# A change to a kernel

A Trainium2 kernel in raw Bass. Each change is traced through the code before it is run; then its result is given, and at the end why.

## The inputs

From the reference program:

~~~python
D_MODEL = 1024
BATCH = 1
SEQ = 1024
DEPTH = 1
DEC_BATCH = 8
DEC_SEQ = 4
PAST_LEN = 8192
PAGE_SIZE = 128
D_CONV = D_MODEL // 2
D_POOL = D_MODEL - D_CONV
D_MIX = D_CONV + D_POOL
CONV_WIDTH = 31
CONV_CTX = CONV_WIDTH - 1
CONV_HEADS = 8
POOL_WINDOWS = (2, 4, 8, 16)
N_POOL_GROUPS = len(POOL_WINDOWS)
POOL_GROUP = D_POOL // N_POOL_GROUPS
POOL_CTX = max(POOL_WINDOWS) - 1
N_MEM = 256
X_HEADS = 4
X_HEAD_DIM = D_MODEL // X_HEADS
D_FF = 4 * D_MODEL
LN_EPS = 1e-5
DN_ALPHA = (2.0 * DEPTH) ** 0.25
DN_BETA = (8.0 * DEPTH) ** -0.25
kernel_name = "hybrid_conv_pool_xattn_decoder_step"
_drawn_inputs = setup_inputs
def setup_inputs(seed: int = 0) -> dict:
    key = jax.random.key(seed)
    ks = iter(jax.random.split(key, 40))
    nrm = lambda shape, scale: jax.random.normal(next(ks), shape, jnp.float32) * scale
    d_in = 2 * D_CONV + D_POOL
    return {
        "x_prompt": nrm((BATCH, SEQ, D_MODEL), 1.0),
        "x_sample": nrm((DEC_BATCH, DEC_SEQ, D_MODEL), 1.0),
        "mem_prompt": nrm((BATCH, N_MEM, D_MODEL), 1.0),
        "cache_mem_k": nrm((DEPTH, DEC_BATCH, N_MEM, X_HEADS, X_HEAD_DIM), 1.0),
        "cache_mem_v": nrm((DEPTH, DEC_BATCH, N_MEM, X_HEADS, X_HEAD_DIM), DN_BETA),
        "state_conv": nrm((DEPTH, DEC_BATCH, CONV_CTX, D_CONV), 0.5),
        "state_pool": nrm((DEPTH, DEC_BATCH, POOL_CTX, D_POOL), 1.0),
        "w_in": nrm((DEPTH, D_MODEL, d_in), D_MODEL ** -0.5),
        "b_in": nrm((DEPTH, d_in), 0.02),
        "conv_w": nrm((DEPTH, CONV_WIDTH, D_CONV), CONV_WIDTH ** -0.5),
        "conv_b": nrm((DEPTH, D_CONV), 0.02),
        "gn_g": 1.0 + nrm((DEPTH, D_CONV), 0.02),
        "gn_b": nrm((DEPTH, D_CONV), 0.02),
        "pool_w": nrm((DEPTH, N_POOL_GROUPS, POOL_GROUP, POOL_GROUP), POOL_GROUP ** -0.5),
        "pool_scale": 1.0 + nrm((DEPTH, D_POOL), 0.1),
        "w_out": nrm((DEPTH, D_MIX, D_MODEL), D_MIX ** -0.5 * DN_BETA),
        "ln1_g": 1.0 + nrm((DEPTH, D_MODEL), 0.02),
        "ln1_b": nrm((DEPTH, D_MODEL), 0.02),
        "xq_w": nrm((DEPTH, D_MODEL, D_MODEL), D_MODEL ** -0.5),
        "xk_w": nrm((DEPTH, D_MODEL, D_MODEL), D_MODEL ** -0.5),
        "xv_w": nrm((DEPTH, D_MODEL, D_MODEL), D_MODEL ** -0.5 * DN_BETA),
        "xo_w": nrm((DEPTH, D_MODEL, D_MODEL), D_MODEL ** -0.5 * DN_BETA),
        "ln2_g": 1.0 + nrm((DEPTH, D_MODEL), 0.02),
        "ln2_b": nrm((DEPTH, D_MODEL), 0.02),
        "w1": nrm((DEPTH, D_MODEL, D_FF), D_MODEL ** -0.5),
        "b1": nrm((DEPTH, D_FF), 0.02),
        "w2": nrm((DEPTH, D_FF, D_MODEL), D_FF ** -0.5 * DN_BETA),
        "b2": nrm((DEPTH, D_MODEL), 0.02),
        "ln3_g": 1.0 + nrm((DEPTH, D_MODEL), 0.02),
        "ln3_b": nrm((DEPTH, D_MODEL), 0.02),
    }
def setup_inputs(seed=0):
    import zlib
    import numpy as np
    out = dict(_drawn_inputs(seed))
    spreads = {}
    factors = {'b_in': 2.689,
     'conv_b': 6.293,
     'gn_g': 21.4,
     'gn_b': 22.128,
     'ln1_g': 2.729,
     'ln1_b': 2.741,
     'ln2_g': 2.706,
     'ln2_b': 2.747,
     'b1': 4.62,
     'b2': 18.826,
     'ln3_g': 7.581,
     'ln3_b': 8.015,
     'pool_scale': 3.84}
    for name, (base, spread) in spreads.items():
        noise = np.random.default_rng([zlib.crc32(name.encode()), seed]).standard_normal(out[name].shape)
        drawn = base * np.exp(spread * noise) if base else spread * noise
        out[name] = __import__('jax').numpy.asarray(drawn.astype(out[name].dtype))
    for name, factor in factors.items():
        out[name] = (out[name] * factor).astype(out[name].dtype)
    return out
~~~

## The kernel

This version passes the check below. Parts that the changes do not touch are left out, as marked.

~~~python
from contextlib import ExitStack
import concourse.bass as bass
from concourse import mybir
P = 128
D = 1024
NB = D // P
TP = 1024
SB, ST = 8, 4
TS = SB * ST
T = TP + TS
D_CONV = 512
CB = D_CONV // P
PB = 4
TAPS = 31
CTX = TAPS - 1
WINDOWS = (2, 4, 8, 16)
PCTX = 15
NMEM = 256
HEADS = 4
FF = 4096
FFG = 4
GB = FF // P // FFG
ALPHA = 2.0 ** 0.25
# ... lines 24 to 29 stand in the diff
PIECES += [(slice(k, k + 4), *c) for c in CHUNKS[1:] for k in range(0, NB, 4)]
SLAB = NB * P
EXT = TP + CTX
DEXT = ST + CTX
PEXT = TP + PCTX
DPEXT = ST + PCTX
BLK = 2 * T
S_IN, S_K, S_V, S_E1, S_E2, S_XQ, S_XO, S_FF = 0, 12, 20, 28, 32, 36, 44, 54
VALUE, GATE, POOLED = (0, 2, 6, 10), (1, 3, 7, 11), (9, 8, 5, 4)
POOL_BANKS = (2, 5, 0, 3)
MEM_SLABS = S_E1 - S_K
NSLAB = S_FF + FFG * 2 * GB
COLS = {}
_at = 0
for _name, _n in (("conv_w", CB * TAPS), ("b_in", 12), ("conv_b", 4), ("gn_g", 4), ("gn_b", 4), ("pool_scale", 4),
                  ("ln1_g", 8), ("ln1_b", 8), ("ln2_g", 8), ("ln2_b", 8), ("ln3_g", 8), ("ln3_b", 8),
                  ("b1", 32), ("b2", 8), ("ramp", 4 * 16), ("eps", 1), ("half", 62)):
    COLS[_name] = _at
    _at += _n
NPAR = _at
NCONST = 3 * P
CHUNK_OF = [0, 0, 0, 1, 1, 1, 2, 2]
SIX = {b: 1 for b in range(6)}
LN_MEAN = {6: 2, 7: 1}
ROWS = (NB, NB, NB - 1)
SUMMED = (0, 7, 14, 20)
E2_LAST = ((2, "E2L"), (0, "E2M"))
def times(n, banks):
# ... lines 58 to 82 left out
APART = ((26, 27, 28, 29), (27, 28, 29))
# ... lines 84 to 102 left out
STAGES += [("W1", times(2, SIX), (2, 5)), ("UP", {}, ()), ("W1B", times(2, SIX), (2, 5)), ("ST", {}, ()), ("W2", *LINEAR), ("C3", LN_MEAN, ()), ("T3", SIX, ())]
FREED, FILLED = {}, {}
_n, _f = {b: 0 for b in range(8)}, {b: 0 for b in range(8)}
for _name, _uses, _silent in STAGES:
    FREED[_name], FILLED[_name] = dict(_n), dict(_f)
# ... lines 108 to 110 left out
def decoder_step(nc, hidden, xT, memT, slabs, pool_w, params, consts, conv_state, pool_state, dec_kv,
# ... lines 112 to 177 left out
    forms_high = [at(f"form_high{i}", [P, 7, 2, HT], f32r, o) for i, o in enumerate((O_Q, O_XH))]
    forms_low = [at(f"form_low{i}", [P, 7, 2, HT], f32r, o + 14 * HT * 4) for i, o in enumerate((O_Q, O_XH))]
    forms_full = [at(f"form_full{i}", [P, 7, 2, HT], f32, o + 14 * HT * 4) for i, o in enumerate((O_Q, O_XH))]
# ... lines 181 to 282 left out
    def _(sp):
# ... lines 284 to 378 left out
        for j in range(1, 4):
            hidden_out(j)
        for V in range(VU):
            for p in range(2):
                sp.wait_ge(sem("w_form_low"), 7 * V + 6 + p)
                sp.wait_ge(sem("weight_sums"), 4 * (V + 1))
                load(S_UP + 2 * V + 2 + p, p)
            if V == VU - 1:
                forms_in(0)
            pair_out(V)
        for j in range(4, NB):
            sp.wait_ge(split_done, S_FF + j + 1)
            load(S_FB + j - 2, j % 2)
            hidden_out(j)
        for U in range(NU):
            sp.wait_ge(sem("w_form_low"), 7 * VU + (7 * U + 6))
            sp.wait_ge(sem("weight_sums"), 4 * VU + (4 * (U + 1)))
            load(S_ST + U + 2, U % 2)
            if U % UNITS == 0 and U // UNITS + 1 < GROUPS:
                forms_in(U // UNITS + 1)
            if U >= NU - UNITS:
                if U == NU - UNITS:
                    sp.wait_ge(sem("st_done"), 7 * VU + (7 * (NU - UNITS)))
                for j in range(2 * (U - NU + UNITS), min(2 * (U - NU + UNITS) + 2, NB - 1)):
                    last_hidden_in(j)
        sp.wait_ge(sem("sums_joined"), 4 * UNITS)
        sp.wait_ge(sem("forms_in"), 64 * GROUPS + 32 * (NB - 1))
        last_hidden_in(NB - 1)
# ... lines 407 to 418 stand in the diff
            sp.wait_ge(sem("y_by_act"), by_act)
            if by_dve:
                sp.wait_ge(sem("y_by_dve"), by_dve)
            sp.dma_start(yT[:, f, a:z], acc[:, f, a:z]).then_inc(sem("y_out"), 16)
        sp.wait_ge(sem("y_out"), 128)
        sp.wait_ge(sem("k_out"), 16)
        sp.wait_ge(sem("v_out"), 16)
        for i in range(CB):
            sp.wait_ge(sem(f"conv_out{i}"), 32)
        for g in range(PB):
            sp.wait_ge(sem(f"pool_out{g}"), 32)
    @block.gpsimd
    def _(pool):
        high_done = sem("high_done")
        own = Own(pool, "pool_own")
        one = ones[:].broadcast_to([P, SLAB])
        pool.memset(ones[:], 1.0).then_inc(sem("one_set"), 1)
        pool.wait_ge(sem("one_set"), 1)
        def split(n, p, turn, own=0, slots=(wh, wl), freed=None, at=None):
            high, low = slots
            slot = p if at is None else at
            pool.wait_ge(sem(f"raw_in{p}"), 16 * (turn + 1 - own // 4))
            pool.wait_ge(used, n - 1 if freed is None else freed)
            pool.sem_inc(sem("slot_turned"), 1)
            pool.tensor_tensor(high[:, slot, :], raw[:, p, :], one, ALU.mult).then_inc(high_done, 1)
            pool.wait_ge(high_done, n + 1 - S_E1)
            pool.tensor_tensor(low[:, slot, :], raw[:, p, :], high[:, slot, :].bitcast(f32), ALU.subtract).then_inc(split_done, 1)
        def splits(lo, hi):
# ... lines 447 to 546 left out
        for g, wn in enumerate(WINDOWS):
# ... lines 548 to 651 left out
        for c, (a, z) in enumerate(CHUNKS):
# ... lines 653 to 714 left out
                .then_inc(sem("form_low_pool"), 1)
        def w_form_low(U, i):
            f = 7 * U + i
            pool.wait_ge(sem("w_form_high"), 7 * VU + (f + 1))
            pool.tensor_tensor(wl_forms[:, f % 8, :], weight_source(U, i), wh_forms[:, f % 8, :].bitcast(f32), ALU.subtract)\
                .then_inc(sem("w_form_low"), 1)
        for j in range(4, NB):
            if j < 6:
                pool.wait_ge(sem("st_done"), 7 * VU - 2 + 2 * (j - 4))
            split(S_FF + j, j % 2, (S_FB + j - 4) // 2, MEM_SLABS, freed=S_FF + 4 if j < 6 else S_FF + j - 1)
            if j == 6:
                form_low(0, 0)
                form_low(0, 4)
            if j == 7:
                form_low(0, 5)
                form_low(0, 6)
        for U in range(NU):
            G = U // UNITS
            for i in range(7):
                w_form_low(U, i)
                if U % UNITS == 3 and G + 1 < GROUPS and i == 5:
                    form_low(G + 1, 0)
                if U % UNITS == 0 and G and i in (0, 3, 6):
                    form_low(G, 4 + i // 3)
        for j in range(2):
            pool.wait_ge(sem("late_w_high"), j + 1)
            pool.tensor_tensor(wl[:, j, :], raw[:, j, :], wh[:, j, :].bitcast(f32), ALU.subtract).then_inc(split_done, 1)
        for j in range(2, NB):
# ... lines 743 to 755 stand in the diff
        pool.wait_ge(sem("tail_rstd"), 1)
        for i, j in enumerate(BY_POOL):
            pool.wait_ge(sem("tail_centred"), i + 1)
            pool.tensor_tensor(acc[:, j, a:z], acc[:, j, a:z], s3[:, 0, a:z], ALU.mult).then_inc(sem("tail_scaled"), 1)
    @block.tensor
    def _(pe):
        def take(b, n):
            if not (isinstance(n, int) and n == 0):
                pe.wait_ge(free[b], n)
        def product(out, w_high, w_low, x_high, x_low, first, last):
            pe.matmul(out, w_high, x_high, start=first, stop=False)
            pe.matmul(out, w_high, x_low, start=False, stop=False)
            return pe.matmul(out, w_low, x_high, start=False, stop=last)
        def slab_chunk(stage, p, c, i, parts, a, z, ready, signal, slots=(wh, wl), slot=None):
            b = 3 * p + c
            slot = p if slot is None else slot
            take(b, FREED[stage][b] + i)
            for k in range(NB):
                if ready:
                    ready(c, k)
                w = slice(k * P, (k + 1) * P)
                high, low = parts(k, a, z)
                last = product(ps[b][:, 0:z - a], slots[0][:, slot, w], slots[1][:, slot, w], high, low, k == 0, k == NB - 1)
            last.then_inc(signal, 1)
        def slab(stage, n, p, i, parts, chunks=CHUNKS, ready=None, slots=(wh, wl), slot=None):
            pe.wait_ge(split_done, n + 1)
            for c, (a, z) in enumerate(chunks):
                slab_chunk(stage, p, c, i, parts, a, z, ready, used if c == len(chunks) - 1 else full[3 * p + c], slots, slot)
        def pair_by_chunks(stage, n0, ready, i=0, parts=None, slots=(wh, wl), after=None, crossed=False):
            for c, (a, z) in enumerate(CHUNKS):
# ... lines 786 to 798 left out
        def pairs(stage, n0, lo, hi, parts, chunks=CHUNKS, ready=None):
            with pe.Fori(lo, hi) as i:
                for p in range(2):
                    slab(stage, n0 + 2 * i + p, p, i, parts, chunks, ready)
        def x_ready(c, k):
            for i, (f, a, _) in enumerate(PIECES):
# ... lines 805 to 812 left out
        with pe.Fori(0, 4) as i:
            for p in range(2):
                pe.wait_ge(sem("split_half"), 2 * i + p + 1)
                take(3 * p, FREED["K"][3 * p] + i)
# ... lines 817 to 822 left out
        def pool_map(g):
# ... lines 824 to 826 left out
            for c, (a, z) in enumerate(CHUNKS):
                turn, b = divmod(3 * g + c, 4)
                b = POOL_BANKS[b]
                take(b, FREED["PM"][b] + turn)
# ... lines 831 to 836 left out
        for i in range(2):
            for n in range(4):
                p = n % 2
                pe.wait_ge(sem("split_half"), S_V - S_K + 4 * i + n + 1)
                for mt in range(2):
                    b = 3 * mt + i
                    if n == 0:
                        take(b, FREED["V"][b])
# ... lines 845 to 860 left out
        def half_chunk(stage, p, turn, k0, m, c, ready=None, slots=(wh, wl), pivoted=False, block_of=None):
            a, z = CHUNKS[c]
            b = 3 * m + c
            if stage == "E2" and c == 2:
                b, stage = E2_LAST[turn % 2]
                b += 3 * m
                take(b, FREED[stage][b] + turn // 2)
            else:
                take(b, FREED[stage][b] + turn)
# ... lines 870 to 884 left out
        def gn_rows(stage, half):
            take(6, FREED[stage][6])
            for c, (a, z) in enumerate(CHUNKS):
# ... lines 888 to 891 left out
        def gn_spread(stage, c, at_banks, row):
            a, z = CHUNKS[c]
            for i, b in enumerate(at_banks):
                take(b, FREED[stage][b])
            for i, b in enumerate(at_banks):
# ... lines 897 to 928 left out
        def ln_stats(n, c):
# ... lines 930 to 940 left out
            take(c, FREED[f"T{n}"][c])
# ... lines 942 to 954 left out
            take(3 + c, FREED[f"T{n}"][3 + c])
# ... lines 956 to 959 left out
        def out_block(c, turn, m):
# ... lines 961 to 967 left out
            if turn == 0 and m == 1:
                b = 6 + c % 2
                take(b, FREED["C1"][b] + c // 2)
# ... lines 971 to 989 left out
        def scores(t):
            pe.wait_ge(sem("q_low"), CHUNK_OF[t] + 1)
            for h in range(HEADS):
                u = 2 * t + h // 2
                b = SCORE[u % 3]
                if h % 2 == 0:
                    take(b, FREED["ATT"][b] + u // 3)
# ... lines 997 to 1004 left out
        def prob_transposes(i, hh):
            for t in range(2):
                pe.wait_ge(sem("prob_done"), 2 * i + t + 1)
                b = TURNED[t]
                take(b, FREED["ATT"][b] + 2 * i + hh)
# ... lines 1010 to 1013 left out
        def values(i, hh):
            pe.wait_ge(sem("prob_t_low"), 2 * (2 * i + hh) + 2)
            for f in range(4):
                b = VALUES[f // 2]
                if f % 2 == 0:
                    take(b, FREED["ATT"][b] + 2 * i + hh)
# ... lines 1020 to 1030 left out
        def dec_scores(n):
            g, h = divmod(n, HEADS)
            if n == 0:
                pe.wait_ge(sem("dec_q"), HEADS)
                take(DSCORE, FREED["DS"][DSCORE])
# ... lines 1036 to 1042 left out
        def dec_transposes():
            take(DTURNED, FREED["DEC"][DTURNED])
# ... lines 1045 to 1050 left out
        def dec_values(n):
            g, half, mt = n // 4, n // 2 % 2, n % 2
            b = 6 + half
            if mt == 0:
                take(b, FREED["DEC"][b] + g)
# ... lines 1056 to 1062 left out
        def dec_pick(g):
            if g == 0:
                take(DPICK, FREED["DEC"][DPICK])
# ... lines 1066 to 1075 left out
        for c, (a, z) in enumerate(CHUNKS):
# ... lines 1077 to 1103 left out
        def xo_chunk(j, c, b, n, slot, high, low, signal):
            a, z = CHUNKS[c]
            take(b, n)
# ... lines 1107 to 1128 left out
        def pivot_2(lo, hi):
            for c in range(lo, hi):
                a, z = CHUNKS[c]
                stage, b = ("C2", 6 + c) if c < 2 else ("C2L", 2)
                take(b, FREED[stage][b])
# ... lines 1134 to 1174 left out
        def up_product(f):
# ... lines 1176 to 1180 left out
            if f < 4:
                for n in (2 * k, 2 * k + 1):
                    take(n, FREED["UP"][n])
# ... lines 1184 to 1196 left out
            last.then_inc(sem("st_done"), 1)
        for f in range(7 * VU):
            up_product(f)
        pe.wait_ge(sem("up_read"), 5 * VU - 1)
        pairs("W1B", S_FF + 4, 0, 2, x_parts)
        def unit_product(U, i):
            G, f, b = U // UNITS, 7 * U + i, U // UNITS % 2
            if U % UNITS == 0:
                pe.wait_ge(*form_order(i, G))
            pe.wait_ge(sem("w_form_low"), 7 * VU + (f + 1))
            k = f % 4
            if f < 4:
                for n in (2 * k, 2 * k + 1):
                    take(n, FREED["ST"][n])
            else:
                pe.wait_ge(sem("st_added"), f - 3)
            for c in range(2):
                out = ps[2 * k + c][:, 0:HT // 2]
                t = slice(c * HT // 2, (c + 1) * HT // 2)
                for kb in range(2):
                    w = slice(kb * P, (kb + 1) * P)
                    last = product(out, wh_forms[:, f % 8, w], wl_forms[:, f % 8, w], forms_high[b][:, i, kb, t],
                                   forms_low[b][:, i, kb, t], kb == 0, kb == 1)
            last.then_inc(sem("st_done"), 1)
        for U in range(NU):
            for i in range(7):
                unit_product(U, i)
        def hidden_ready(c, k):
# ... lines 1225 to 1231 stand in the diff
                pe.wait_ge(split_done, LATE + j + 1)
            if c == 0 and j < 2:
                pe.wait_ge(sem("st_added"), 7 * NU - 3 + b // 2)
            take(b, FREED["W2"][b] + j // 2)
            for k in range(NB):
                if j == 0:
                    hidden_ready(c, k)
                w = slice(k * P, (k + 1) * P)
# ... lines 1240 to 1246 stand in the diff
                pe.wait_ge(sem("row_summed"), 20 + (SUMMED[c]))
# ... lines 1248 to 1261 stand in the diff
                means = pe.matmul(mean, inv_d, acc[:, NB - 1, a:z], start=False, stop=True)
            means.then_inc(full[c], 1)
            pe.wait_ge(sem("row_squared"), 24 + (NB * (c + 1)))
            if not whole:
                variances = pe.matmul(var, inv_d, s3[:, 3, a:z], start=False, stop=True)
            variances.then_inc(full[3 + c], 1)
# ... lines 1268 to 1277 stand in the diff
        own = Own(act, "act_own")
        def first_high(p):
            act.wait_ge(sem(f"raw_in{p}"), 16)
            act.copy(wh[:, p, :], raw[:, p, :]).then_inc(sem("in_w_high"), 1)
        first_high(0)
        for i, (f, a, z) in enumerate(PIECES):
            if i == 4:
                first_high(1)
            act.wait_ge(sem(f"x_in{i}"), 16)
            act.copy(xh[:, f, a:z], xf[:, f, a:z]).then_inc(sem("x_high"), 1)
        act.wait_ge(sem("mem_in"), 16)
        act.copy(mem[:, 0], memf[:, 1]).then_inc(sem("mem_high"), 1)
        act.wait_ge(sem("const_in"), 32)
        def in_high(n):
            p = n % 2
            act.wait_ge(sem(f"raw_in{p}"), 16 * (n // 2 + 1))
            act.wait_ge(used, n - 1)
            act.copy(wh[:, p, :], raw[:, p, :]).then_inc(sem("in_w_high"), 1)
        def gate_part(i, n, j, func, bias):
            p = n % 2
            for c, (a, z) in enumerate(CHUNKS):
                b = slab_arrived(act, "IN", n, p, c, n // 2)
                act.activation(s[:, j, a:z], ps[b][:, 0:z - a], func, bias=col("b_in", bias)).then_inc(free[b], 1)
        def value(i):
            if i >= 1:
                act.wait_ge(sem("u_done"), 2 * i)
            gate_part(i, VALUE[i], 3, ACT.Identity, i)
        def gate(i):
# ... lines 1306 to 1311 left out
        def pool_inputs(g):
            n = POOLED[g]
            p, turn = n % 2, n // 2
            for c, (a, z) in enumerate(CHUNKS):
# ... lines 1316 to 1335 left out
        def scale_tokens(g):
            act.wait_ge(sem("tokens_read"), PB - g)
            for tokens in (qf[:, CB + g, PCTX:PEXT], pool_dec(g)[:, :, PCTX:DPEXT]):
                act.activation(tokens, tokens, ACT.Copy, scale=float(WINDOWS[g])).then_inc(sem("tokens_scaled"), 1)
# ... lines 1340 to 1346 left out
        def tap_product(i, n, part):
            act.activation(parts[part], qf[:, i, APART[i][n]:APART[i][n] + TP], ACT.Copy,
                           scale=col("conv_w", TAPS * i + APART[i][n])).then_inc(sem("tap_product_k_full"), 1)
# ... lines 1350 to 1403 left out
        def pool_high(g):
# ... lines 1405 to 1407 left out
            for c, (a, z) in enumerate(CHUNKS):
# ... lines 1409 to 1411 left out
                act.activation(q[:, CB + g, 0, a:z], ps[b][:, 0:z - a], ACT.Copy, scale=col("pool_scale", g))\
# ... lines 1413 to 1448 left out
        for c, (a, z) in enumerate(CHUNKS):
            for i, b in enumerate(MEAN_AT[c]):
# ... lines 1451 to 1454 left out
        def gn_outputs(c):
            a, z = CHUNKS[c]
            for i in range(CB + 1):
                if i < CB:
                    b = RSTD_AT[c][i]
                    act.wait_ge(free[b], FREED[f"R{c}"][b] + 1)
                    act.activation(qf[:, i, T + a:T + z], qf[:, i, a:z], ACT.Silu, scale=col("gn_g", i), bias=col("gn_b", i))\
# ... lines 1462 to 1480 left out
        def ln_1():
# ... lines 1482 to 1493 left out
                    act.activation(squares[:, j % 4, a:z] if j else s[:, 1, a:z], xf[:, j, a:z], ACT.Square)\
                        .then_inc(sem("row_squared"), 1)
            mean_square, std, affine = ln_parts(1, s)
            first(0)
            gn_outputs(2)
            square(0, 0, 7)
            first(1)
            square(0, 7, NB)
            for c in (1, 2):
                square(c, 0, 3)
                mean_square(c - 1)
                std(c - 1)
                square(c, 3, 5)
                if c == 1:
                    affine(0, 0)
                    square(c, 5, 7)
                    first(2)
                    square(c, 7, NB)
                    affine(0, 1)
                else:
                    out_high_half(S_XQ + 1)
                    square(c, 5, NB)
                    affine(1, 0)
                    affine(1, 1)
            mean_square(2)
            std(2)
            out_high_half(S_XQ + 2)
# ... lines 1521 to 1537 stand in the diff
                            act.wait_ge(sem("ln_scaled"), 4 * c + 12 * (n - 1) + j // 2 + 1)
                        act.activation(x[:, j, a:z], x[:, j, a:z], ACT.Identity, scale=col(f"ln{n}_g", j),
                                       bias=col(f"ln{n}_b", j)).then_inc(sem("x_norm"), 1)
                    if j > 4 * half and n < 3:
                        act.wait_ge(sem("x_norm"), NB * (3 * (n - 1) + c) + j)
                        act.copy(xh[:, j - 1, a:z], xf[:, j - 1, a:z]).then_inc(sem("x_norm_high"), 1)
            return mean_square, std, affine
        def ln_chunks(n, scr):
            mean_square, std, affine = ln_parts(n, scr)
            def square(j, c):
                a, z = CHUNKS[c]
                act.wait_ge(sem(f"ln_d{j}"), BY_CHUNK[n] + c + 1)
                if j == 7:
                    act.wait_ge(sem("ln_sq6_used"), BY_CHUNK[n] + c + 1)
                act.activation(scr[:, 3, a:z], xf[:, j, a:z], ACT.Square).then_inc(sem(f"ln_sq{j}"), 1)
            def late_square(k):
                a, z = CHUNKS[2]
                act.wait_ge(sem("ln_d_late"), k + 1)
                if k >= 3:
                    act.wait_ge(sem("ln_sq_late_used"), k - 2)
                o = 0 if k % 2 == 0 else a
                out = scr[:, 3, o:o + z - a] if k else scr[:, 1, a:z]
                act.activation(out, xf[:, SECOND[k], a:z], ACT.Square).then_inc(sem("ln_sq_late"), 1)
            square(6, 0)
            square(7, 0)
            square(6, 1)
            mean_square(0)
            std(0)
# ... lines 1566 to 1570 left out
            affine(0, 0)
            affine(0, 1)
# ... lines 1573 to 1575 left out
            affine(1, 0)
# ... lines 1577 to 1579 left out
            affine(1, 1)
# ... lines 1581 to 1584 left out
            affine(2, 0)
            affine(2, 1)
        ln_1()
        with act.Fori(0, 3) as i:
            for p in range(2):
                for c, (a, z) in enumerate(CHUNKS):
                    b = slab_arrived(act, "XQ", S_XQ + 2 * i + p, p, c, i)
                    act.activation(q[:, bass.ds(2 * i + p, 1), 0, a:z], ps[b][:, 0:z - a].unsqueeze(1), ACT.Copy,
                                   scale=SCALE).then_inc(sem("q_high"), 1)
        def last_q_high(c, p):
            a, z = CHUNKS[c]
            b = slab_arrived(act, "XQ", S_XQ + 6 + p, p, c, 3)
            act.activation(q[:, 6 + p, 0, a:z], ps[b][:, 0:z - a], ACT.Copy, scale=SCALE).then_inc(sem("q_high"), 1)
# ... lines 1598 to 1694 left out
        def up_block(j):
            p, stage, turn = j % 2, "W1" if j < 4 else "W1B", j % 4 // 2
            for c, (a, z) in enumerate(CHUNKS):
# ... lines 1698 to 1705 left out
        def sum_begin(*blocks):
            for j in blocks:
                act.activation(acc[:, j, :], xh[:, j, :].bitcast(f32), ACT.Identity, scale=ALPHA, bias=col("b2", j)).then_inc(sem("sum_begun"), 1)
# ... lines 1709 to 1766 left out
                sum_begin(V - 2)
        for j in range(4, NB):
            if j == NB - 1:
                for i in range(4):
                    w_form_high(0, i)
            up_block(j)
            if j == 4:
                act.wait_ge(sem("w_form_low"), 7 * VU)
                act.wait_ge(sem("up_sums"), 7 * VU)
                form_high(0, *FORM_HIGHS)
            if j == 5:
                sum_begin(6, 7)
        for U in range(NU):
            G = U // UNITS
            for i in range(7):
                if U or i >= 4:
                    w_form_high(U, i)
                turn = {(2, 0): 0, (2, 3): 2, (2, 5): 5, (2, 6): 6, (3, 0): 3, (3, 2): 1, (3, 4): 4}.get((U % UNITS, i))
                if turn is not None and G + 1 < GROUPS:
                    form_high(G + 1, turn)
        def late_w_high(j):
            n = LAST + j
            act.wait_ge(sem(f"raw_in{j % 2}"), 16 * (n // 2 + 1 - MEM_SLABS // 4))
            act.wait_ge(sem("st_done"), 7 * VU + (7 * NU if j else 7 * NU - 4))
            if j < 2:
                act.copy(wh[:, j, :], raw[:, j, :]).then_inc(sem("late_w_high"), 1)
                return
            if j >= 6:
# ... lines 1795 to 1801 stand in the diff
                    act.wait_ge(sem("row_added"), 20 + (SUMMED[c] + j - 2))
                act.activation(s3[:, 2 + j % 2 if j else 1, a:z], acc[:, j, a:z], ACT.Square).then_inc(sem("row_squared"), 1)
        mean_square, std, affine = ln_parts(3, s3, acc)
        late_w_high(0)
        late_w_high(1)
        late_w_high(2)
        late_w_high(3)
        late_w_high(4)
        for j in range(3):
            square_3(0, j, j + 1)
            late_w_high(5 + j)
        square_3(0, 3, NB)
        for c in (1, 2):
            square_3(c, 0, 3)
            mean_square(c - 1)
# ... lines 1817 to 1832 stand in the diff
        for j in BY_ACT:
            if j in BY_POOL:
                act.wait_ge(sem("tail_scaled"), BY_POOL.index(j) + 1)
            else:
                act.wait_ge(sem("ln_scaled"), 32 + j // 2 + 1)
            act.activation(acc[:, j, a:z], acc[:, j, a:z], ACT.Identity, scale=col("ln3_g", j), bias=col("ln3_b", j))\
                .then_inc(sem("y_by_act"), 1)
    @block.vector
    def _(dve):
        own = Own(dve, "dve_own")
        stt, tt, ts = dve.scalar_tensor_tensor, dve.tensor_tensor, dve.tensor_scalar
        def first_low(p):
            dve.wait_ge(sem("in_w_high"), p + 1)
            tt(wl[:, p, :], raw[:, p, :], wh[:, p, :].bitcast(f32), ALU.subtract).then_inc(split_done, 1)
        first_low(0)
        for i, (f, a, z) in enumerate(PIECES):
            if i == 4:
                first_low(1)
            dve.wait_ge(sem("x_high"), i + 1)
            tt(xl[:, f, a:z], xf[:, f, a:z], xh[:, f, a:z].bitcast(f32), ALU.subtract).then_inc(sem("x_low"), 1)
        dve.wait_ge(sem("mem_high"), 1)
        tt(mem[:, 1], memf[:, 1], mem[:, 0].bitcast(f32), ALU.subtract).then_inc(sem("mem_low"), 1)
        dve.wait_ge(sem("const_in"), 32)
        dve.wait_ge(sem("pad_done"), 2)
        def tap(i, k):
            u, w = qf[:, i, k:k + TP], col("conv_w", TAPS * i + k)
            if k == 0:
                dve.wait_ge(sem("u_done"), 2 * (i + 1))
# ... lines 1861 to 1884 left out
        def mix_low(g):
            for c, (a, z) in enumerate(CHUNKS):
# ... lines 1887 to 1895 left out
        def e1_join(j, *chunks):
            dve.wait_ge(sem("x_restored"), j + 1)
            for c in chunks:
# ... lines 1899 to 1907 left out
        def gn_centre(c):
            a, z = CHUNKS[c]
            for i, b in enumerate(MEAN_AT[c]):
                dve.wait_ge(full[b], FILLED[f"M{c}"][b] + 1)
                tt(qf[:, i, a:z], qf[:, i, a:z], ps[b][:, 0:z - a], ALU.subtract).then_inc(free[b], 1)
        def gn_scale(c):
            a, z = CHUNKS[c]
            for i, b in enumerate(RSTD_AT[c]):
# ... lines 1916 to 1927 left out
        conv(CB - 1, 29, 30)
        mix_low(2)
        conv(CB - 1, 30)
        mix_low(3)
        e1_join(0, 0, 1, 2)
        e1_join(1, 0, 1, 2)
        gn_centre(0)
        e1_join(2, 0, 1)
        gn_centre(1)
        e1_join(2, 2)
        e1_join(3, 0)
        gn_centre(2)
        e1_join(3, 1, 2)
        row = slice(0, CHUNKS[0][1])
        dve.wait_ge(free[6], FREED["GV"][6] + 1)
        dve.reciprocal(s[:, 0, row], s[:, 0, row]).then_inc(sem("gn_rstd"), 1)
        e1_join(4, 0, 1, 2)
        gn_scale(0)
        e1_join(5, 0, 1, 2)
        gn_low(0, 0)
        gn_low(0, 1)
        e1_join(6, 0)
        gn_low(0, 2)
        e1_join(6, 1)
        gn_low(0, 3)
        e1_join(6, 2)
        gn_scale(1)
        e1_join(7, 0, 1)
# ... lines 1956 to 1964 stand in the diff
                    dve.wait_ge(sem("ln_d_late"), NB)
                elif n == 1:
                    dve.wait_ge(sem("row_joined"), NB * (c + 1))
                elif n == 3:
                    dve.wait_ge(sem("row_joined"), 24 + (NB * (c + 1)))
                else:
                    dve.wait_ge(sem("ln_d7"), BY_CHUNK[n] + c + 1)
# ... lines 1972 to 1978 stand in the diff
                if h == 0:
                    own.done(ins)
                else:
# ... lines 1982 to 1992 stand in the diff
                if h == 1:
                    dve.wait_ge(sem("ln_scaled"), 12 * (n - 1) + 4 * (c + 1))
                    dve.sem_inc(free[3 + c], 1)
            return variance, centre, invert, scale
        def ln_last(n, scr, join, late):
            def shifted(j, c):
                a, z = CHUNKS[c]
                join(j, c, a, z)
                tt(xf[:, j, a:z], xf[:, j, a:z], scr[:, 2, a:z], ALU.subtract).then_inc(sem(f"ln_d{j}"), 1)
                if j == 6:
                    dve.wait_ge(sem("ln_d6"), BY_CHUNK[n] + c + 1)
                    own.link(tt(scr[:, 0, a:z], scr[:, 0, a:z], xf[:, j, a:z], ALU.add))
            variance, centre, invert, scale = norm_parts(n, scr)
            shifted(6, 0)
            shifted(7, 0)
            shifted(6, 1)
            variance(0)
            centre(0, 0)
            invert(0)
            scale(0, 0)
            shifted(7, 1)
            centre(0, 1)
            scale(0, 1)
            join_late, shift_late = late
            join_late(0)
            variance(1)
            centre(1, 0)
            join_late(1)
# ... lines 2021 to 2023 left out
            scale(1, 0)
# ... lines 2025 to 2027 left out
            scale(1, 1)
# ... lines 2029 to 2035 left out
            scale(2, 0)
            scale(2, 1)
        def ln_1():
            variance, centre, invert, scale = norm_parts(1, s)
# ... lines 2040 to 2100 left out
            scale(0, 0)
# ... lines 2102 to 2106 left out
            scale(0, 1)
# ... lines 2108 to 2114 left out
            scale(1, 0)
            centre(1, 1)
            scale(1, 1)
# ... lines 2118 to 2120 left out
            scale(2, 0)
            centre(2, 1)
            scale(2, 1)
# ... lines 2124 to 2127 left out
        with dve.Fori(0, 3) as i:
            for p in range(2):
                for c, (a, z) in enumerate(CHUNKS):
# ... lines 2131 to 2358 left out
        def up_weight_sums(V):
# ... lines 2360 to 2367 left out
            for k, (out, x, y, op) in enumerate(((t1, b12, b11, ALU.subtract), (b12, b22, b12, ALU.subtract), (t2, b12, b11, ALU.add),
# ... lines 2369 to 2428 left out
        for j in range(4, NB):
            if j == NB - 1:
                unit_weight_sums(1, 0, 1, 2, 3)
            if j == 4:
                form_sums(0, 2, 3, 1, 4)
            if j == 5:
                form_low(0, BY_DVE_FORMS[0])
            block_low(j)
            for b in ((), (6,), (7,), ())[j - 4]:
                sum_set(b)
            if j == 6:
                form_low(0, BY_DVE_FORMS[1])
                form_low(0, BY_DVE_FORMS[2])
                unit_weight_sums(0, 0, 1, 2, 3)
        for U in range(NU):
            G, r = divmod(U, UNITS)
            for i in range(7):
                add_product(U, i)
                if U + 2 < NU and i in (3, 4, 5):
                    unit_weight_sums(U + 2, *((0, 1), (2,), (3,))[i - 3])
                if G + 1 < GROUPS:
                    turn = {(1, 1): 2, (1, 6): 3, (2, 1): 1, (2, 2): 4}.get((r, i))
                    if turn is not None:
                        form_sums(G + 1, turn)
                    turn = {(2, 6): 2, (3, 1): 1, (3, 6): 3}.get((r, i))
                    if turn is not None:
                        form_low(G + 1, turn)
                elif i < 3:
# ... lines 2457 to 2463 stand in the diff
            b = slab_arrived(dve, "W2", LATE + j, j % 2, c, j // 2)
            tt(acc[:, j, a:z], acc[:, j, a:z], ps[b][:, 0:z - a], ALU.add).then_inc(free[b], 1)
            dve.wait_ge(free[b], FREED["W2"][b] + j // 2 + 1)
            if j == 0:
                dve.sem_inc(sem("ln3_first"), 1)
                return
            if j == 1:
                dve.wait_ge(full[6 + c % 2], FILLED["C3"][6 + c % 2] + c // 2 + 1)
            for i in ((0, 1) if j == 1 else (j,)):
                tt(acc[:, i, a:z], acc[:, i, a:z], pivot, ALU.subtract).then_inc(sem("row_joined"), 1)
            dve.wait_ge(sem("row_joined"), 24 + (NB * c + j + 1))
            if j < ROWS[c]:
                if j > 1:
                    dve.wait_ge(sem("row_summed"), 20 + (SUMMED[c] + j - 1))
                tt(total if j < ROWS[c] - 1 else s3[:, 0, a:z], total if j > 1 else acc[:, 0, a:z], acc[:, j, a:z], ALU.add)\
                    .then_inc(sem("row_summed"), 1)
            if j == NB - 1:
                dve.wait_ge(sem("row_summed"), 20 + (SUMMED[c + 1]))
                dve.sem_inc(free[6 + c % 2], 1)
        def blocks_3(c, lo, hi):
            for j in range(lo, hi):
                block_3(c, j)
                if c == 0 and j >= UNITS:
# ... lines 2487 to 2494 stand in the diff
            blocks_3(c, 4, 5)
            scale(c - 1, 0)
# ... lines 2497 to 2505 stand in the diff
        own.done(tt(acc[:, 0:n, a:z], acc[:, 0:n, a:z], over_blocks(ps[2][:, 0:z - a], n), ALU.subtract))
        invert(2)
        dve.sem_inc(sem("tail_inverted"), 1)
        dve.wait_ge(sem("tail_rstd"), 1)
        for j in range(0, n, 2):
            x2 = acc[:, j:j + 2, a:z]
            tt(x2, x2, over_blocks(ps[5][:, 0:z - a], 2), ALU.mult).then_inc(sem("ln_scaled"), 1)
        for j in BY_DVE:
            dve.wait_ge(sem("ln_scaled"), 32 + j // 2 + 1)
            ts(acc[:, j, a:z], acc[:, j, a:z], col("ln3_g", j), col("ln3_b", j), ALU.mult, ALU.add).then_inc(sem("y_by_dve"), 1)
    ctx.close()
def kernel(x_prompt, x_sample, mem_prompt, cache_mem_k, cache_mem_v, state_conv, state_pool,
           w_in, b_in, conv_w, conv_b, gn_g, gn_b, pool_w, pool_scale, w_out,
           ln1_g, ln1_b, xq_w, xk_w, xv_w, xo_w, ln2_g, ln2_b, w1, b1, w2, b2, ln3_g, ln3_b):
    import numpy as np
    import concourse.bacc as bacc
    from concourse import mybir as mb
    from concourse.bass_utils import run_bass_kernel_spmd as run
    def feature_major(a):
        a = np.asarray(a)
        return a.reshape(a.shape[0], -1, P).transpose(2, 1, 0)
    def blocks(w, k=NB):
        w = np.asarray(w)
        return w.reshape(k, P, -1, P).transpose(2, 1, 0, 3).reshape(-1, P, k * P)
    def paired(w):
        return blocks(w, 4).reshape(4, 2, P, 4 * P).transpose(0, 2, 1, 3).reshape(4, P, SLAB)
    x = np.concatenate([np.asarray(x_prompt).reshape(TP, D), np.asarray(x_sample).reshape(TS, D)])
# ... lines 2533 to 2585 left out
~~~

## The check

Each version is built for the chip and then run in the instruction-level simulator with its race detector on. The run must end, and the outputs must be finite and agree with the reference within bounds. A version can fail by a data race, a semaphore race, a deadlock, NaN or inf, wrong values, a read of memory that it has not written, or a refusal by the build. The simulator fills memory that was never written with NaN and refuses most reads of bytes that still belong to an earlier tile.

## Change 1, to the kernel above

~~~diff
--- before.py
+++ after.py
@@ -24,6 +24,7 @@
 SCALE = 256.0 ** -0.5
 EPS = 1e-5
 CHUNKS = ((0, 384), (384, 768), (768, 1056))
+CHUNKS_3 = ((0, 416), (416, 832), (832, 1056))
 TILES = tuple(128 * t for t in range(8)) + (T - P,)
 NT = len(TILES)
 PIECES = [(slice(k, k + 2), *CHUNKS[0]) for k in range(0, NB, 2)]
@@ -407,12 +408,12 @@
         for j in range(2, NB):
             sp.wait_ge(split_done, LATE + j - 1)
             load(LAST + j, j % 2)
-        for c, (a, z) in enumerate(CHUNKS[:2]):
+        for c, (a, z) in enumerate(CHUNKS_3[:2]):
             for h in range(2):
                 sp.wait_ge(sem("x_norm"), NB * (6 + c) + 4 * (h + 1))
                 f = slice(4 * h, 4 * h + 4)
                 sp.dma_start(yT[:, f, a:z], acc[:, f, a:z]).then_inc(sem("y_out"), 16)
-        a, z = CHUNKS[2]
+        a, z = CHUNKS_3[2]
         for k in range(4):
             f = slice(2 * k, 2 * k + 2)
             by_act, by_dve = (sum(j < 2 * k + 2 for j in done) for done in (BY_ACT, BY_DVE))
@@ -743,13 +744,13 @@
             pool.wait_ge(sem("late_w_high"), j + 1)
             pool.tensor_tensor(late_low[:, j - 2, :], raw[:, j % 2, :], late_high[:, j - 2, :].bitcast(f32), ALU.subtract)\
                 .then_inc(split_done, 1)
-        for c, (a, z) in enumerate(CHUNKS):
+        for c, (a, z) in enumerate(CHUNKS_3):
             for j in range(1, ROWS[c]):
                 pool.wait_ge(sem("row_squared"), 24 + (NB * c + j + 1))
                 if j > 1:
                     pool.wait_ge(sem("row_added"), 20 + (SUMMED[c] + j - 1))
                 pool.tensor_tensor(s3[:, 1, a:z], s3[:, 1, a:z], s3[:, 2 + j % 2, a:z], ALU.add).then_inc(sem("row_added"), 1)
-        a, z = CHUNKS[2]
+        a, z = CHUNKS_3[2]
         pool.wait_ge(sem("tail_mean"), 1)
         for j in BY_POOL:
             pool.tensor_tensor(acc[:, j, a:z], acc[:, j, a:z], s3[:, 2, a:z], ALU.subtract).then_inc(sem("tail_centred"), 1)
@@ -1225,7 +1226,7 @@
             if c == 0 and k in (0, NB - 1):
                 pe.wait_ge(sem("forms_in"), 64 * GROUPS + (32 * NB if k else 32 * (NB - 1)))
         def down_chunk(j, c):
-            a, z = CHUNKS[c]
+            a, z = CHUNKS_3[c]
             b = 3 * (j % 2) + c
             high, low, slot = (wh, wl, j) if j < 2 else (late_high, late_low, j - 2)
             if c == 0:
@@ -1240,7 +1241,7 @@
                 last = product(ps[b][:, 0:z - a], high[:, slot, w], low[:, slot, w], *q_parts(k, a, z), k == 0, k == NB - 1)
             last.then_inc(used if c == 2 else full[b], 1)
         def pivot_3(c):
-            a, z = CHUNKS[c]
+            a, z = CHUNKS_3[c]
             b = 6 + c % 2
             pe.wait_ge(sem("ln3_first"), c + 1)
             if c:
@@ -1248,14 +1249,14 @@
             take(b, FREED["C3"][b] + c // 2)
             pe.matmul(ps[b][:, 0:z - a], inv128, acc[:, 0, a:z], start=True, stop=True).then_inc(full[b], 1)
         def stats_3(c):
-            a, z = CHUNKS[c]
+            a, z = CHUNKS_3[c]
             mean, var = ps[c][:, 0:z - a], ps[3 + c][:, 0:z - a]
             take(c, FREED["T3"][c])
-            take(3 + c, FREED["T3"][3 + c])
             whole = c < 2
             pe.wait_ge(sem("row_summed"), 20 + (SUMMED[c + 1]))
             means = pe.matmul(mean, inv_d, s3[:, 0, a:z], start=True, stop=whole)
             pe.wait_ge(sem("row_added"), 20 + (SUMMED[c + 1]))
+            take(3 + c, FREED["T3"][3 + c])
             variances = pe.matmul(var, inv_d, s3[:, 1, a:z], start=True, stop=whole)
             pe.wait_ge(sem("row_joined"), 24 + (NB * (c + 1)))
             if not whole:
@@ -1268,10 +1269,12 @@
         for c in range(3):
             for j in range(NB):
                 down_chunk(j, c)
+                if j == 0 and c == 2:
+                    stats_3(1)
                 if j == 1:
                     pivot_3(c)
-                    if c:
-                        stats_3(c - 1)
+                    if c == 1:
+                        stats_3(0)
         stats_3(2)
     @block.scalar
     def _(act):
@@ -1521,17 +1524,18 @@
             affine(2, 0)
             affine(2, 1)
         def ln_parts(n, scr, x=xf):
+            chunks = CHUNKS_3 if n == 3 else CHUNKS
             def mean_square(c):
-                a, z = CHUNKS[c]
+                a, z = chunks[c]
                 act.wait_ge(full[c], FILLED[f"T{n}"][c] + 1)
                 act.activation(scr[:, 0, a:z], ps[c][:, 0:z - a], ACT.Square).then_inc(sem("ln_mean_sq"), 1)
             def std(c):
-                a, z = CHUNKS[c]
+                a, z = chunks[c]
                 act.wait_ge(sem("ln_var"), 3 * (n - 1) + c + 1)
                 y = ps[3 + c][:, 0:z - a]
                 act.activation(y, y, ACT.Sqrt, bias=col("eps")).then_inc(sem("ln_std"), 1)
             def affine(c, half):
-                a, z = CHUNKS[c]
+                a, z = chunks[c]
                 for j in range(4 * half, 4 * half + 5):
                     if j < 4 * half + 4:
                         if j % 2 == 0:
@@ -1795,7 +1799,7 @@
                 act.wait_ge(sem("sums_joined"), 4 * UNITS)
             act.copy(late_high[:, j - 2, :], raw[:, j % 2, :]).then_inc(sem("late_w_high"), 1)
         def square_3(c, lo, hi):
-            a, z = CHUNKS[c]
+            a, z = CHUNKS_3[c]
             for j in range(lo, hi):
                 act.wait_ge(sem("row_joined"), 24 + (NB * c + j + 1))
                 if j >= 3:
@@ -1817,16 +1821,15 @@
             std(c - 1)
             square_3(c, 3, 6)
             affine(c - 1, 0)
-            square_3(c, 6, NB - 1)
+            square_3(c, 6, NB)
             if c == 1:
-                square_3(c, 7, NB)
-            affine(c - 1, 1)
-        square_3(2, 7, NB)
-        a, z = CHUNKS[2]
+                affine(c - 1, 1)
+        a, z = CHUNKS_3[2]
         mean_square(2)
         act.wait_ge(sem("row_added"), 20 + (SUMMED[3]))
         act.copy(s3[:, 2, a:z], ps[2][:, 0:z - a]).then_inc(sem("tail_mean"), 1)
         std(2)
+        affine(1, 1)
         act.wait_ge(sem("tail_inverted"), 1)
         act.wait_ge(sem("ln_var"), 9)
         act.copy(s3[:, 0, a:z], ps[5][:, 0:z - a]).then_inc(sem("tail_rstd"), 1)
@@ -1956,9 +1959,10 @@
         gn_scale(2)
         e1_join(7, 2)
         def norm_parts(n, scr, x=xf):
+            chunks = CHUNKS_3 if n == 3 else CHUNKS
             i0 = 3 * (n - 1)
             def variance(c):
-                a, z = CHUNKS[c]
+                a, z = chunks[c]
                 dve.wait_ge(full[3 + c], FILLED[f"T{n}"][3 + c] + 1)
                 dve.wait_ge(sem("ln_mean_sq"), i0 + c + 1)
                 if n == 2 and c == 2:
@@ -1972,7 +1976,7 @@
                 y = ps[3 + c][:, 0:z - a]
                 tt(y, y, scr[:, 0, a:z], ALU.subtract).then_inc(sem("ln_var"), 1)
             def centre(c, h):
-                a, z = CHUNKS[c]
+                a, z = chunks[c]
                 dve.wait_ge(full[c], FILLED[f"T{n}"][c] + 1)
                 x4 = x[:, 4 * h:4 * h + 4, a:z]
                 ins = tt(x4, x4, over_blocks(ps[c][:, 0:z - a], 4), ALU.subtract)
@@ -1982,11 +1986,11 @@
                     ins.then_inc(free[c], 1)
                     dve.wait_ge(free[c], FREED[f"T{n}"][c] + 1)
             def invert(c):
-                a, z = CHUNKS[c]
+                a, z = chunks[c]
                 dve.wait_ge(sem("ln_std"), i0 + c + 1)
                 own.link(dve.reciprocal(ps[3 + c][:, 0:z - a], ps[3 + c][:, 0:z - a]))
             def scale(c, h):
-                a, z = CHUNKS[c]
+                a, z = chunks[c]
                 for j in (4 * h, 4 * h + 2):
                     x2 = x[:, j:j + 2, a:z]
                     tt(x2, x2, over_blocks(ps[3 + c][:, 0:z - a], 2), ALU.mult).then_inc(sem("ln_scaled"), 1)
@@ -2457,7 +2461,7 @@
                     join(r, i)
         variance, centre, invert, scale = norm_parts(3, s3, acc)
         def block_3(c, j):
-            a, z = CHUNKS[c]
+            a, z = CHUNKS_3[c]
             pivot, total = ps[6 + c % 2][:, 0:z - a], ps[7 - c % 2][:, 0:z - a]
             if c == 0 and j >= UNITS:
                 join_first(j - UNITS)
@@ -2487,8 +2491,9 @@
                     join_last(j - UNITS)
         blocks_3(0, 0, NB)
         for c in (1, 2):
-            blocks_3(c, 0, 3)
+            blocks_3(c, 0, 4 - c)
             variance(c - 1)
+            blocks_3(c, 4 - c, 3)
             centre(c - 1, 0)
             blocks_3(c, 3, 4)
             invert(c - 1)
@@ -2497,9 +2502,11 @@
             blocks_3(c, 5, 6)
             centre(c - 1, 1)
             blocks_3(c, 6, 7)
-            scale(c - 1, 1)
+            if c == 1:
+                scale(c - 1, 1)
             blocks_3(c, 7, NB)
-        a, z = CHUNKS[2]
+        scale(1, 1)
+        a, z = CHUNKS_3[2]
         n = NB - len(BY_POOL)
         variance(2)
         dve.wait_ge(sem("tail_mean"), 1)
~~~

### Trace

1. The diff, in order.
   - `CHUNKS_3 = ((0, 416), (416, 832), (832, 1056))` is new.
   - SP writes `yT` from `acc` by the new ranges.
   - Pool adds squares in `s3` rows 1 to 3, and handles the tail, by the new ranges.
   - PE: `down_chunk`, `pivot_3` and `stats_3` take the new ranges. `take(3 + c, ...)` moves below the `row_added` wait. `stats_3(1)` moves from after `pivot_3(2)` to right after `down_chunk(0, 2)`.
   - ACT: `ln_parts` and `square_3` take the new ranges. `square_3(c, 6, NB)` is merged. `affine(1, 1)` moves behind `std(2)`.
   - DVE: `norm_parts` and `block_3` take the new ranges. `variance(c - 1)` comes after `blocks_3(c, 0, 4 - c)`. `scale(1, 1)` moves behind `blocks_3(2, 7, NB)`.

2. Widths: 416, 416 and 224 fp32 are 1664, 1664 and 896 bytes. The Trainium skill's PSUM page gives a bank 2 KiB and one matmul at most one bank, so `ps[b][:, 0:z - a]` fits. The three ranges cover 0 to 1056 without gap or overlap. For n = 1 and 2 `chunks` is still `CHUNKS`. This closes.

3. Does a consumer in the last stage still use the old ranges? `down_chunk`, `block_3`, `square_3`, Pool's additions, `pivot_3`, `stats_3`, mean square, std, affine, variance, centre, invert, scale, the tail and the output DMAs all move together. `sum_begin` writes `acc[:, j, :]` whole. `hidden_ready` waits on `forms_in` for whole blocks at c = 0 only. No mixed range is seen.

4. PE with `stats_3(1)` early. It writes banks 1 and 4, while `down_chunk(0, 2)` writes bank 2 and `down_chunk(1, 2)` bank 5, so no bank is shared.
   - `take(1, FREED["T3"][1])` needs the even blocks of c = 1 added, and bank 4 needs the odd ones.
   - `row_summed` must reach 20 + SUMMED[2] = 34, which DVE's `block_3(1, 7)` gives.
   - `row_added` must reach 34 too. Pool's seven additions for c = 1 give it, needing `row_squared` 24 + 8 + 8 = 40, the last of `square_3(1, 6, NB)` on ACT.
   - Before those squares ACT has only `mean_square(0)`, `std(0)` and `affine(0, 0)`, which need `stats_3(0)` and `scale(0, 0)`.
   
   None of these needs `down_chunk(1, 2)`. Does PE block itself here? No: everything `stats_3(1)` waits for belongs to c = 0 or c = 1, whose products were issued earlier.

5. The moved `take(3 + c, ...)` still precedes the first write of bank 3 + c, the `variances` matmul. The mean group may be open in bank c meanwhile, but it is in another bank. This closes.

6. `pivot_3(2)` uses bank 6. It waits for `ln3_first` 3, given by `block_3(2, 0)`, and for `row_summed` 20 + SUMMED[2] = 34, after the c = 1 running total in `ps[6]` is finished. `block_3(2, 0)` needs only `down_chunk(0, 2)`, issued before `stats_3(1)`. This closes.

7. DVE for c = 1: `4 - c` is 3, so the order is `blocks_3(1, 0, 3)`, `variance(0)`, then an empty `blocks_3(1, 3, 3)`. ACT runs `square_3(1, 0, 3)` and then `mean_square(0)`. The third square waits for `row_joined` 24 + 8 + 3 = 35. Blocks 0 to 2 of c = 1 have brought it there: `block_3(1, 1)` joins blocks 0 and 1, and `block_3(1, 2)` joins block 2. `variance(0)` then gets `ln_mean_sq` 7. This trip proceeds.

8. DVE for c = 2: `4 - c` is 2. The order is `blocks_3(2, 0, 2)`, `variance(1)`, `blocks_3(2, 2, 3)`. What does `variance(1)` wait for?
   - `dve.wait_ge(full[3 + c], ...)` on bank 4, which step 4 shows arriving.
   - `dve.wait_ge(sem("ln_mean_sq"), i0 + c + 1)` with i0 = 3 * 2 = 6 and c = 1, that is 8.

   The value 8 comes from `mean_square(1)`: three increments each for n = 1 and n = 2, then `mean_square(0)` and `mean_square(1)` of n = 3.

9. Where is `mean_square(1)` on ACT? The loop `for c in (1, 2):` has `square_3(c, 0, 3)` and then `mean_square(c - 1)`. Those lines lie between two hunks and are not altered; the hunk starts at `std(c - 1)`. So for c = 2 ACT must first get through `square_3(2, 0, 3)`. Its third pass, j = 2, executes `act.wait_ge(sem("row_joined"), 24 + (NB * c + j + 1))`, that is 24 + 16 + 3 = 43.

10. What is `row_joined` when DVE reaches `variance(1)`? It is 24 from the first norm, 8 each from c = 0 and c = 1, and 2 from `block_3(2, 1)`, whose `for i in ((0, 1) if j == 1 else (j,))` subtracts the pivot from blocks 0 and 1. `block_3(2, 0)` returns after `ln3_first` and adds none. The sum is 42. The 43rd increment is in `block_3(2, 2)`, which DVE now issues after `variance(1)`.

11. Could another route give the 43rd `row_joined` or the 8th `ln_mean_sq`? The counts are exact: DVE's own wait in `block_3` is `24 + (NB * c + j + 1)` after its own increment, so one block is one increment, and `mean_square` is the one printed source of `ln_mean_sq`. DVE stands at `variance(1)` waiting for ACT. ACT stands in the third pass of `square_3(2, 0, 3)` waiting for DVE. Both are in-order queues, as the Trainium skill's PSUM page says of ScalarE and VectorE. The cycle closes on every schedule.

12. The remaining places, briefly. `scale(1, 1)` still precedes the tail's `ln_scaled` increments, and it raises the count to 32, which `affine(1, 1)` needs at its last pair. `affine(1, 1)` after `std(2)` waits for nothing that lies behind it: DVE issues `scale(1, 1)` before `variance(2)`. The copy into `s3[:, 2, a:z]` waits for `row_added` 40, after Pool's last read of that row. The `y_out` total stays 4 + 4 DMAs, 128. These close.

13. Ranking: steps 8 to 11 give a certain stop on every schedule. No race, wrong value or build refusal over operands precedes it in the printed lines. The forecast is a deadlock between DVE at `variance(1)` and ACT at the third square of c = 2: DVE's variance moved one block earlier while ACT still squares three blocks before `mean_square(1)`.

Verdict before the run: it deadlocks (chance of passing: 2 in 100).

### Result

The version deadlocked.

~~~text
DeadlockException: Deadlock detected!
simulate(): machine quiescent with 43 timeline(s) still parked — deadlock:
  core 0 I-10964: parked on SemWait { wait: SyncWait { sync_type: semaphore, id: 110, ant_name: Some("bank_free2"), wait_mode: sem_ge_imm, wait_value: Some(38), wait_reg: None }, receive_overhead_ns: 29 }
  core 0 I-10
~~~

## Trying a fix

Steps 8 to 11 found this: DVE in `variance(1)` needs `ln_mean_sq` 8, while ACT needs `row_joined` 43. The cut message shows only a park on `bank_free2` at 38, likely PE's `take` in `down_chunk(4, 2)`, starved because `block_3(2, 2)` never frees bank 2.

~~~diff
--- before.py
+++ after.py
@@ -1817,8 +1817,8 @@
         square_3(0, 3, NB)
         for c in (1, 2):
-            square_3(c, 0, 3)
+            square_3(c, 0, 4 - c)
             mean_square(c - 1)
             std(c - 1)
-            square_3(c, 3, 6)
+            square_3(c, 4 - c, 6)
             affine(c - 1, 0)
             square_3(c, 6, NB)
~~~

For c = 2 ACT now squares two blocks, needing `row_joined` 42, which DVE gives before `variance(1)`. Then `mean_square(1)` gives 8, `variance(1)` gives `ln_var` for `std(1)`, and block 2 is joined before ACT squares it. For c = 1 the order is unchanged. Each square still runs once, in order, so `row_squared` keeps its counts. The remaining risk is a second fault in left-out lines, such as bank or scratch reuse with the wider ranges; it looks modest. Chance of passing: 83 in 100.

The patched version passed the check.

The run confirms that ending ACT's first squares at `4 - c` removes the deadlock in the simulator; the patched version was not run on a chip. It cures the fault: `variance(1)` keeps its early place, and no wait is dropped. For c = 2 the square of block 2 now follows `std(1)`. Restoring DVE's three blocks would also mend it, but would undo that hunk. That PE was parked in `down_chunk(4, 2)` stays a guess over left-out counts.

## Why change 1 failed

Deciding rule, from the code's counts and the PSUM page's strict FIFO queues of ScalarE and VectorE: two in-order queues stop for good when each waits for an increment that lies behind the other's wait; one such wait alone is harmless if the other queue can go on. Before the change, `blocks_3(c, 0, 3)` stood ahead of `variance(c - 1)` on both trips, matching ACT's three squares. By this rule a chip would hang too (not run).

The trace in hindsight. The forecast was right, and steps 8 to 11 decided it. The message does not name their pair of waits; its wait on `bank_free2` likely follows from them. Step 8 rested partly on left-out calls for the three `mean_square` increments of n = 2, though `i0 = 3 * (n - 1)` bears the count out. The pass of the patched version settles, for the simulator, the doubts closed in steps 2 to 6 and 12: the new ranges, the early `stats_3(1)`, the moved `take` and the late `affine(1, 1)`. It tested them together, not one by one.

To carry over. When a change moves one engine's step ahead of a block in a counted handshake, recount for every loop trip what the partner engine must have received before it can give the awaited signal. Here c = 1 kept the old order and only c = 2 closed a cycle, against ACT lines that the diff did not touch.
